# A change to a kernel

A Trainium2 kernel in Tile. Each change is traced through the code before it is run; then its result is given, and at the end why.

## The inputs

From the reference program:

~~~python
D_MODEL = 1024
BATCH = 1
SEQ = 256
DEPTH = 1
N_META = 16
ATTN_HEADS = 4
ATTN_HEAD_DIM = 64
ATTN_VALUE_DIM = 2 * ATTN_HEAD_DIM
ATTN_WIDTH = ATTN_HEADS * ATTN_VALUE_DIM
CONV_WIDTH = D_MODEL - ATTN_WIDTH
CONV_K = 3
MIX_WIDTH = ATTN_WIDTH + CONV_WIDTH
IN_PROJ_WIDTH = 3 * ATTN_WIDTH + 3 * CONV_WIDTH
N_EXPERTS = 16
EC_CAPACITY_FACTOR = 2
D_FF_EXPERT = 2 * D_MODEL
ROPE_THETA = 10000.0
Q_BLOCK = 128
NORM_EPS = 1e-6
N_BRANCHES = 4
BRANCH_WIDTH = 512
D_FF = 4 * D_MODEL
DN_HEADS = 4
DN_HEAD_DIM = 128
DN_CONV = 4
DN_CHUNK = 64
MLA_HEADS = 4
MLA_Q_RANK = 256
MLA_KV_RANK = 128
MLA_NOPE = 128
MLA_ROPE = 64
MLA_V = 128
MLA_QK_DIM = MLA_NOPE + MLA_ROPE
SG_GROUPS = 4
SG_GROUP_DIM = 128
SG_CHUNK = 128
FOX_HEADS = 4
FOX_HEAD_DIM = 128
D_IN = sum(IN_SPLITS)
_drawn_inputs = setup_inputs
def setup_inputs(seed=0):
    out = dict(first_inputs(seed))
    for name, value in second_inputs(seed + 1).items():
        if name != "x":
            out[name + "_2"] = value
    return out
def setup_inputs(seed=0):
    import zlib
    import numpy as np
    out = dict(_drawn_inputs(seed))
    spreads = {}
    factors = {'lambda_q1': 8.0,
     'attn_subln_g': 3.729,
     'ffn_norm_g': 3.964,
     'mla_q_norm_g_2': 6.351,
     'mla_kv_norm_g_2': 3.432,
     'mla_qk_q_g_2': 6.075,
     'mla_qk_k_g_2': 6.016,
     'fox_q_norm_g_2': 4.181,
     'fox_k_norm_g_2': 4.613,
     'dn_out_norm_g_2': 3.466,
     'sg_v_norm_g_2': 4.938,
     'sg_b_s_2': 3.411}
    for name, (base, spread) in spreads.items():
        noise = np.random.default_rng([zlib.crc32(name.encode()), seed]).standard_normal(out[name].shape)
        drawn = base * np.exp(spread * noise) if base else spread * noise
        out[name] = __import__('jax').numpy.asarray(drawn.astype(out[name].dtype))
    for name, factor in factors.items():
        out[name] = (out[name] * factor).astype(out[name].dtype)
    return out
~~~

## The kernel

This version passes the check below. Parts that the changes do not touch are left out, as marked.

~~~python
from contextlib import ExitStack, nullcontext
import numpy as np
import concourse.bass as bass
import concourse.tile as tile
from concourse import mybir
F32 = mybir.dt.float32
F32R = mybir.dt.float32r
BF = mybir.dt.bfloat16
I32 = mybir.dt.int32
AF = mybir.ActivationFunctionType
ALU = mybir.AluOpType
AX = mybir.AxisListType
PSUM = bass.MemoryType.PSUM
EPS = 1e-6
NE = 16
CAP = 34
L1 = 272
TT = ((128, 16), (128, 144), (16, 0))
MR = 48
CONST = {}
def _consts():
    f = np.float32
    out, at = [], 0
    def put(name, a):
        nonlocal at
        a = np.asarray(a, f)
        full = np.zeros((128, a.shape[1]), f)
        full[: a.shape[0]] = a
        CONST[name] = (at, a.shape[1], a.shape[0])
        out.append(full)
        at += a.shape[1]
    i = np.arange(128)
    put("ident", np.eye(128))
    rot = np.zeros((128, 128))
    for b in range(0, 128, 64):
        for j in range(32):
            rot[b + 32 + j, b + j] = -1.0
            rot[b + j, b + 32 + j] = 1.0
    put("rot", rot)
# ... lines 40 to 44 left out
    put("tri", (i[:, None] <= i[None, :]))
    put("ones", np.ones((128, 128)))
    put("iota", np.broadcast_to(np.arange(1, CAP + 1, dtype=f), (128, CAP)))
    return np.concatenate(out, axis=1)
CONSTS1 = _consts()
class Ctx:
    holds = []
def persistent(g, ctx):
    tc, nc = g.tc, g.nc
    g.slots, g.nchunk = [], -1
    g.ws, g.nsplit = [], -1
    g.cst = ctx.enter_context(tc.tile_pool(name="cst", bufs=1))
    g.ident = g.cst.tile([128, 128], F32, name="ident")
# ... lines 58 to 64 left out
def load_ident(g):
    at, n, _ = CONST["ident"]
    g.nc.scalar.dma_start(g.ident, g.I["consts"][:, at : at + n])
def load_const(g, pool, name, tag=None, eng=None):
    at, n, rows = CONST[name]
    t = pool.tile([rows, n], F32, tag=tag or "c_" + name, name="c_" + name)
    (eng or g.nc.sync).dma_start(t, g.I["consts"][:rows, at : at + n])
    return t
class Split:
    def __init__(self, tiles, per, cols):
        self.tiles, self.per, self.cols = tiles, per, cols
    def __getitem__(self, ix):
        p, k = ix[0], ix[1]
        if self.cols:
            lo = ix[2].start
            i = lo // self.per
            return self.tiles[i][p, k, lo - i * self.per : ix[2].stop - i * self.per]
        return self.tiles[k // self.per][(p, k % self.per) + tuple(ix[2:])]
def load(g, src, a, b, loads=1):
    nc = g.nc
    g.nchunk += 1
    pool = g.slots[g.nchunk % len(g.slots)]
    r = pool.tile([128, 2048], F32, tag="raw", name="raw")
    rv = r[:, : a * b].rearrange("p (a b) -> p a b", a=a)
    for i in range(loads):
# ... lines 90 to 98 stand in the diff
    else:
# ... lines 100 to 123 stand in the diff
    r = pool.tile([128, n], F32, tag=tag, name="rs_r")
    ins = nc.vector.tensor_scalar(t[:rows], ss[:rows], 1.0 / width, EPS, op0=ALU.mult, op1=ALU.add)
    nc.gpsimd.tensor_tensor(r[:rows], t[:rows], g.nhalf[:rows, :n], op=ALU.pow)
    return (r, ins) if first else r
def keep_warm(g, n, ins, p):
    z = g.ident.bitcast(BF)
    with g.tc.issue_after(ins.ins):
        for _ in range(n):
            g.nc.tensor.matmul(p[:, :256], z[:, 0:128], z, start=True, stop=True)
def block1(g):
    tc, nc, I = g.tc, g.nc, g.I
    lam_init = 0.8 - 0.6
    tw = dict(reuse_waits="tile")
    p1 = g.cl.enter_context(tc.tile_pool(name="p1", bufs=1))
    cM = ExitStack()
    w = cM.enter_context(tc.tile_pool(name="w_1", bufs=2, side="right"))
    g.ws, g.nsplit = [w], -1
    px = cM.enter_context(tc.tile_pool(name="px", bufs=1, side="right"))
    x2 = p1.tile([MR, 1024], F32, name="x2")
    xin = [g.h[:, 0], g.h[:, 1], x2]
    vec = p1.tile([128, 21], F32, name="vec")
    cw, fg = vec[:, 0:12].rearrange("p (j k) -> p j k", j=3), vec[:, 12:20]
    convh = px.tile([128, 4, L1], F32R, name="convh")
    convl = px.tile([128, 4, L1], F32R, name="convl")
    hT = px.tile([128, 8, L1], F32, name="hT")
    qT = px.tile([128, 4, L1], F32, tag="qT", name="qT")
    kT = px.tile([128, 4, L1], F32, tag="kT", name="kT")
    with ExitStack() as cA:
        sm = cA.enter_context(tc.tile_pool(name="sm1", bufs=4))
        pA = cA.enter_context(tc.tile_pool(name="pA", bufs=1))
        wA = cA.enter_context(tc.tile_pool(name="wA", bufs=2))
        w3 = cA.enter_context(tc.tile_pool(name="w3", bufs=2))
        ps = cA.enter_context(tc.tile_pool(name="psA", bufs=2, space=PSUM))
        pt = cA.enter_context(tc.tile_pool(name="psT", bufs=2, space=PSUM))
        pz = cA.enter_context(tc.tile_pool(name="psZ", bufs=1, space=PSUM))
        pa = cA.enter_context(tc.tile_pool(name="psO", bufs=2, space=PSUM))
# ... lines 160 to 173 stand in the diff
        xh = pA.tile([128, 8, L1], F32R, name="xh")
        xl = pA.tile([128, 8, L1], F32R, name="xl")
        mg = p1.tile([128, 8], F32, name="mg")
        vr = pA.tile([21, 128], F32, name="vr")
        vv = pA.tile([128, 3, 4, 128], F32, name="vv")
        ucv = pA.tile([128, 4, L1 + 2], F32, name="ucv")
        osb = [pA.tile([128, 4, 128], F32, name=f"osb{i}") for i in range(2)]
        osm = pA.tile([128, 128], F32, name="osm")
        R = pA.tile([128, L1], F32, name="R")
        R2 = pA.tile([128, L1], F32, name="R2")
        ones = pA.tile([128, 128], F32, name="ones1")
        zero = wA.tile([128, 128], F32, tag="aT", name="zero")
        nc.vector.memset(zero, 0.0)
        nc.gpsimd.memset(ones, 1.0)
# ... lines 188 to 233 stand in the diff
                    nc.vector.tensor_scalar(
                        dg[i][:rows, :rows], g.ident[:rows, :rows], r[:rows, i : i + 1], None, op0=ALU.mult
                    )
            with tc.issue_after(mm.ins):
                for i, (rows, col) in enumerate(TT):
                    nc.tensor.matmul(p[:, col : col + rows], ones[:rows], dg[i][:rows, :rows], start=True, stop=True)
            nc.vector.tensor_copy(R, p[:, :L1])
            for t in (cos, sin):
                nc.gpsimd.tensor_tensor(t, t, R, op=ALU.mult)
            nc.gpsimd.tensor_tensor(R2, R, R, op=ALU.mult)
            return r
        def rope(dst, p, scale):
            s = w3.tile([128, L1], F32, tag="rs_s", name="rope_s")
            nc.scalar.activation(s, p[:, :L1], AF.Copy, scale=scale)
            rp = pt.tile([128, 512], F32, tag="pt", name="rope_r")
            nc.tensor.matmul(rp[:, :L1], rot, s, start=True, stop=True)
# ... lines 250 to 253 left out
        def softmax_T(s, rows):
# ... lines 255 to 258 left out
            for j in range(2):
                nc.scalar.activation(
                    e[:rows, j], s[:rows, j, :L1], AF.Exp, bias=nm[:rows, j : j + 1], accum_out=sums[:rows, j : j + 1]
# ... lines 262 to 270 left out
            p = pa.tile([128, 512], F32, tag="pt", name="aT_p")
            for kt, (kr, kc) in enumerate(TT):
                nc.tensor.transpose(p[:kr, kt * 128 : kt * 128 + rows], a1[:rows, kc : kc + kr], g.ident[:rows, :rows])
# ... lines 274 to 278 left out
        def attend(h):
            for i, (rows, col) in enumerate(TT[:2]):
                s = pz.tile([128, 2, 512], F32, tag="pz", name="scores")
                for j in range(2):
                    nc.tensor.matmul(
                        s[:rows, j, :L1],
                        qT[64 * j : 64 * j + 64, h, col : col + rows],
                        kT[64 * j : 64 * j + 64, h, :],
# ... lines 287 to 290 left out
                o = pa.tile([128, 512], F32, tag="pt", name="o_p")
                for kt, (kr, kc) in enumerate(TT):
# ... lines 293 to 295 left out
                nc.scalar.activation(osb[i][:, h], o[:rows, :128], AF.Copy)
        def attend_meta():
            s = pz.tile([128, 2, 512], F32, tag="pz", name="scores")
            nc.vector.memset(s[:, :, :L1], 0.0)
            for h in range(4):
                for j in range(2):
                    nc.tensor.matmul(
                        s[32 * h : 32 * h + 16, j, :L1],
                        qT[64 * j : 64 * j + 64, h, 0:16],
                        kT[64 * j : 64 * j + 64, h, :],
# ... lines 306 to 309 left out
            o = pa.tile([128, 512], F32, tag="pt", name="o_p")
            nc.vector.memset(o[:, :128], 0.0)
            for kt, (kr, kc) in enumerate(TT):
# ... lines 313 to 317 left out
            nc.scalar.activation(osm, o[:, :128], AF.Copy)
        def subln(src, n, col, rows):
            sq = wA.tile([128, 4, 128], F32, tag="e", name="osq")[:, :n]
            nc.gpsimd.tensor_tensor(sq, src, src, op=ALU.mult)
            ss = sm.tile([128, 4], F32, tag="oss", name="oss")
            nc.vector.tensor_reduce(ss[:, :n], sq, axis=AX.X, op=ALU.add)
            r = rstd(g, sm, ss[:, :n], 128, n, 128, tag=f"ors{n}")
            nc.vector.tensor_tensor(
                sq, src, r.rearrange("p (h o) -> p h o", o=1).to_broadcast([128, n, 128]), op=ALU.mult
            )
            p = pt.tile([128, 512], F32, tag="pt", name="mixT_p")
            for h in range(n):
                nc.tensor.transpose(p[:, h * 128 : h * 128 + 128], sq[:, h], g.ident)
            pv = p[:, : n * 128].rearrange("p (h t) -> p h t", h=4)[:, :, :rows]
            mh = atth[:, :, col : col + rows]
            nc.scalar.activation(mh, pv, AF.Copy, scale=sub8)
            nc.vector.scalar_tensor_tensor(
                attl[:, :, col : col + rows], pv, sub8, mh.bitcast(F32), op0=ALU.mult, op1=ALU.subtract
            )
        def vblock(b, p):
            s = w3.tile([128, L1], F32, tag="rs_s", name="v_s")
            nc.scalar.activation(s, p[:, :L1], AF.Copy)
            q = pt.tile([128, 512], F32, tag="pt", name="v_p")
            for i, (rows, col) in enumerate(TT):
                nc.tensor.transpose(q[:rows, i * 128 : i * 128 + 128], s[:, col : col + rows], g.ident)
            nc.vector.tensor_tensor(
                vv[:, 0:2, b],
                q[:, 0:256].rearrange("p (a b) -> p a b", a=2),
                r[:, 0:2].rearrange("p (h o) -> p h o", o=1).to_broadcast([128, 2, 128]),
                op=ALU.mult,
# ... lines 348 to 360 stand in the diff
            nc.vector.tensor_copy(vec, p[:, 0:21])
            nc.vector.tensor_scalar(sub8, vec[:, 20:21], 1.0 - lam_init, None, op0=ALU.mult)
            lp = wA.tile([128, 2, 64], F32, tag="e", name="lp")
            nc.vector.tensor_tensor(lp, lamv[:, 0::2], lamv[:, 1::2], op=ALU.mult)
            ls = pA.tile([128, 2], F32, name="ls")
            nc.vector.tensor_reduce(ls, lp, axis=AX.X, op=ALU.add)
            le = pA.tile([128, 2], F32, name="le")
            nc.scalar.activation(le, ls, AF.Exp)
            nc.vector.tensor_tensor(nlam, le[:, 1:2], le[:, 0:1], op=ALU.subtract)
            nc.vector.tensor_scalar(nlam, nlam, -lam_init, None, op0=ALU.add)
        lamv = pA.tile([128, 4, 64], F32, name="lamv")
        kinds = {"q": 0, "k": 512, "v": 1024, "x": 1536, "b": 2048, "c": 2560}
# ... lines 373 to 402 stand in the diff
                    rope(kT[:, b], p, 1.0)
                elif kd == "v":
                    vblock(b, p)
# ... lines 406 to 411 stand in the diff
                    u = ucv[:, b, 1 : L1 + 1]
                    nc.vector.tensor_tensor(u, p[:, :L1], u, op=ALU.mult)
                    nc.gpsimd.tensor_tensor(u, u, R2, op=ALU.mult)
                else:
                    t = w3.tile([128, L1], F32, tag="rs_s", name="cv")
                    nc.scalar.activation(t, ucv[:, b, 0:L1], AF.Copy, scale=cw[:, 0, b : b + 1])
                    for tap in (1, 2):
                        nc.vector.scalar_tensor_tensor(
                            t, ucv[:, b, tap : tap + L1], cw[:, tap, b : b + 1], t, op0=ALU.mult, op1=ALU.add
                        )
                    nc.gpsimd.tensor_tensor(t, t, R, op=ALU.mult)
# ... lines 423 to 433 stand in the diff
    g.Sg = rx.tile([128, 2, 8, 64], F32, name="Sg")
    nc.gpsimd.memset(g.xg, 0.0)
    nc.gpsimd.memset(g.Sg, 0.0)
    g.S = rx.tile([128, 2, 8, CAP], F32R, name="S")
    g.Sm = rx.tile([MR, 8, CAP], F32R, name="Sm")
    g.pos = rx.tile([128, 3, NE], F32, tag="pos", name="pos")
    g.aff = aff = rx.tile([128, 3, NE], F32, tag="aff", name="aff")
    with ExitStack() as c1:
        pB = c1.enter_context(tc.tile_pool(name="pB", bufs=1, **tw))
        po = c1.enter_context(tc.tile_pool(name="psO", bufs=2, space=PSUM, **tw))
        pt = c1.enter_context(tc.tile_pool(name="psR", bufs=4, space=PSUM, **tw))
# ... lines 445 to 447 left out
        nc.vector.tensor_tensor(gw, gw, fg.rearrange("p (k o) -> p k o", o=1).to_broadcast([128, 8, NE]), op=ALU.mult)
        tri = pB.tile([128, 128], BF, name="tri")
        trim = pB.tile([16, MR], BF, name="trim")
        one = pB.tile([128, 128], BF, name="one")
        nc.vector.tensor_copy(tri, trif)
        nc.vector.memset(trim, 0.0)
        nc.vector.tensor_copy(trim[:, 0:16], trif[:16, :16])
        nc.vector.tensor_copy(trim[:, 32:48], trif[:16, :16])
        nc.vector.memset(one, 1.0)
        four = pB.tile([128, NE], F32, name="four")
        nc.vector.tensor_tensor(four, g.ident[:, 0:NE], g.ident[:, 32 : 32 + NE], op=ALU.add)
        for a in (64, 96):
            nc.vector.tensor_tensor(four, four, g.ident[:, a : a + NE], op=ALU.add)
# ... lines 461 to 466 left out
        sqj = pB.tile([128, 256], BF, name="sqj")
        def logits(ds):
            ins = None
            for d in ds[::-1]:
                c = 32 * (d % 4)
                with tc.issue_after(ins.ins) if ins else nullcontext():
                    i = nc.tensor.matmul(lgT[c : c + NE, :L1], gw[:, d], hT[:, d], start=(d < 4), stop=(d > 3))
                ins = ins or i
        for c in range(4):
            cs = slice(c * 256, c * 256 + 256)
            wh, wl = chunk(g, I["w_out"][0][:, cs].rearrange("(k p) f -> p k f", p=128), 8, 256, cols=True)
            for j in range(2):
                d = 2 * c + j
                js = slice(j * 128, j * 128 + 128)
                o = po.tile([128, 512], F32, tag="po", name="wo_p")
                for n, k in enumerate((4, 5, 6, 7, 0, 1, 2, 3)):
                    mh, ml = (atth, attl) if k < 4 else (convh, convl)
                    nc.tensor.matmul(o[:, :L1], wh[:, k, js], mh[:, k % 4], start=(n == 0), stop=False)
                    nc.tensor.matmul(o[:, :L1], wh[:, k, js], ml[:, k % 4], start=False, stop=False)
                    nc.tensor.matmul(o[:, :L1], wl[:, k, js], mh[:, k % 4], start=False, stop=(n == 7))
                nc.vector.tensor_tensor(hT[:, d], o[:, :L1], hT[:, d], op=ALU.add)
            if c:
                logits(((0, 1, 2, 3), (4, 5), (6, 7))[c - 1])
            p = pt.tile([128, 512], F32, tag="pt", name="h_p")
            pm = pt.tile([128, 512], F32, tag="pt", name="hm_p")
            for j in range(2):
                d = 2 * c + j
                hm3 = pB.tile([128, MR], F32, tag="hm3", bufs=2, name="hm3")
                nc.gpsimd.tensor_copy(hm3.rearrange("p (o t) -> p o t", o=3), mb(hT[:, d, 0:16], 3))
                for i, (rows, col) in enumerate(TT[:2]):
                    u = p[:, i * 256 + j * 128 : i * 256 + j * 128 + 128]
                    nc.tensor.transpose(u, hT[:, d, col : col + rows], g.ident)
                nc.tensor.transpose(pm[:MR, j * 128 : j * 128 + 128], hm3, g.ident)
# ... lines 500 to 502 left out
            for i in range(3):
                rows, src = (MR, pm[:MR, :256]) if i == 2 else (128, p[:, i * 256 : i * 256 + 256])
                last = nc.scalar.activation(sqj[:rows], src, AF.Square, accum_out=ss[:rows, i, c : c + 1])
            if c < 3:
                nc.vector.tensor_copy(g.h[:, :, cs], p.rearrange("p (t f) -> p t f", t=2))
                nc.vector.tensor_copy(x2[:, cs], pm[:MR, :256])
        for i, (rows, col) in enumerate(TT):
            ins = nc.tensor.matmul(tok[:rows, i], lgs[:, col : col + rows], four, start=True, stop=True)
        warm(g.W[0], ins)
        cM.close()
        if g.dbg and "h1" in g.dbg:
            nc.sync.dma_start(g.dbg["h1"][0:16], x2[0:16])
# ... lines 515 to 526 left out
        r, ins = rstd(g, pB, ss3, 128, 3, 1024, tag="r3", first=True)
        nc.vector.tensor_reduce(nb, tok, axis=AX.X, op=ALU.max)
        nc.vector.tensor_tensor(z, tok, b3(nb), op=ALU.subtract)
        ins = nc.vector.tensor_tensor(z, z, b3(r), op=ALU.mult)
        with tc.issue_after(ins.ins):
            nc.vector.tensor_copy(g.h[:, :, cs], p.rearrange("p (t f) -> p t f", t=2))
        ins = nc.scalar.activation(aff, z, AF.Exp)
        with tc.issue_after(ins.ins):
            nc.scalar.activation(x2[:, cs], pm[:MR, :256], AF.Copy)
# ... lines 536 to 539 left out
        affT_p = pt.tile([128, 512], F32, tag="pt", name="affT_p")
        for i, (rows, col) in enumerate(TT):
            ins = nc.tensor.transpose(affT_p[:NE, col : col + rows], aff[:rows, i], g.ident[:rows, :rows])
        warm(g.W[1], ins)
        affT = pB.tile([NE, L1], F32, name="affT")
        sel = pB.tile([NE, L1], F32, name="sel")
        selm = pB.tile([NE, MR], F32, name="selm")
        m8 = pB.tile([NE, 8], F32, name="m8")
        for n in range(5):
            src = affT if n else affT_p[:NE, :L1]
            nc.vector.max(m8, src)
# ... lines 551 to 560 stand in the diff
            if i == 2:
                src, rows = selm, MR
            nc.tensor.transpose(p[:rows, i * NE : i * NE + NE], src, g.ident[:NE, :NE])
        st3 = pB.tile([128, 3, NE], BF, name="selT")
        nc.vector.tensor_copy(st3[:MR, 2], p[:MR, 2 * NE : 3 * NE])
        nc.vector.tensor_copy(st3[:, 0:2], p[:, : 2 * NE].rearrange("p (t e) -> p t e", t=2))
        pp = pt.tile([128, 512], F32, tag="pt", name="pos_p")
        nc.tensor.matmul(pp[:MR, 2 * NE : 3 * NE], trim, st3[:16, 2], start=True, stop=True)
        for i in range(2):
# ... lines 570 to 573 left out
            ins = nc.tensor.matmul(o, tri, st3[:, i], start=False, stop=True)
        warm(g.W[2], ins)
        ins = nc.vector.tensor_tensor(
            g.pos[:, 0:2], pp[:, : 2 * NE].rearrange("p (t e) -> p t e", t=2), st3[:, 0:2], op=ALU.mult
        )
        with tc.issue_after(ins.ins):
            nc.vector.tensor_tensor(g.pos[:MR, 2], pp[:MR, 2 * NE : 3 * NE], st3[:MR, 2], op=ALU.mult)
        g.hh, g.hl = [], []
        ph = c1.enter_context(tc.tile_pool(name="hs", bufs=2, side="right", **tw))
        for i in range(2):
            a = rt.tile([128, 1024], F32R, tag=f"hh{i}", name=f"hh{i}")
            b = rt.tile([128, 1024], F32R, tag=f"hl{i}", name=f"hl{i}")
            hs = ph.tile([128, 1024], F32, tag="hs", name="hs")
            with tc.issue_after(late):
                nc.scalar.activation(a, g.h[:, i], AF.Copy, scale=r[:, i : i + 1])
            with tc.issue_after(late):
                nc.scalar.activation(hs, g.h[:, i], AF.Copy, scale=r[:, i : i + 1])
            nc.gpsimd.tensor_tensor(b, hs, a.bitcast(F32), op=ALU.subtract)
            g.hh.append(a)
            g.hl.append(b)
        g.hm = rt.tile([MR, 1024], F32R, tag="hm", name="hm")
        ml = slice(32, 48)
        with tc.issue_after(late):
            nc.scalar.activation(g.hm, x2, AF.Copy, scale=r[:MR, 2:3])
        with tc.issue_after(late):
            nc.scalar.activation(x2[ml], x2[ml], AF.Copy, scale=r[ml, 2:3])
        nc.gpsimd.tensor_tensor(g.hm[ml], x2[ml], g.hm[ml].bitcast(F32), op=ALU.subtract)
def places(g, hf):
    nc = g.nc
    es = slice(hf * 8, hf * 8 + 8)
    io = g.iota.rearrange("p (o c) -> p o c", o=1)
    ps = g.pos[:, :, es].rearrange("p t (e o) -> p t e o", o=1)
    for i in range(3):
        rows = MR if i == 2 else 128
        nc.vector.tensor_tensor(
            g.Sm if i == 2 else g.S[:, i],
            io[:rows].to_broadcast([rows, 8, CAP]),
            ps[:rows, i].to_broadcast([rows, 8, CAP]),
            op=ALU.is_equal,
        )
def weigh(g, hf):
    es = slice(hf * 8, hf * 8 + 8)
    for i in range(2):
        ins = g.nc.gpsimd.tensor_tensor(
            g.Sg[:, i, :, 0:CAP],
            g.S[:, i].bitcast(F32),
            g.aff[:, i, es].rearrange("p (e o) -> p e o", o=1).to_broadcast([128, 8, CAP]),
# ... lines 621 to 623 left out
def gather(g, ps):
    nc = g.nc
    parts = [(h[i], g.S[:, i]) for i in range(2) for h in (g.hh, g.hl)] + [(g.hm, g.Sm)]
    for k in range(8):
        p = ps.tile([128, 512], F32, tag="mt", name="gat_p")
        o = p[:, : 8 * CAP]
        for n, (h, S) in enumerate(parts):
# ... lines 631 to 634 left out
        xg = g.xg[:, k, :, 0:CAP]
        if k % 2:
            nc.scalar.activation(xg, pv, AF.Copy, scale=g.fg[:, k : k + 1])
        else:
            nc.vector.tensor_scalar(xg, pv, g.fg[:, k : k + 1], None, op0=ALU.mult)
def moe(g, pc):
    tc, nc, I = g.tc, g.nc, g.I
    HALF = (slice(0, 64), slice(64, 128))
    with ExitStack() as c:
        wk = c.enter_context(tc.tile_pool(name="wkm", bufs=2))
        ps = c.enter_context(tc.tile_pool(name="psm", bufs=2, space=PSUM))
        def pair(p, x, w, first, last):
            for n in range(2):
                nc.tensor.matmul(p[HALF[n]], x, w[:, n * 512 : n * 512 + 512], start=first, stop=last)
        for e in range(g.NEXP):
            if e == 0:
                places(g, 0)
                gather(g, ps)
                last = weigh(g, 0)
            if e == min(8, g.NEXP - 1):
                with tc.issue_after(last.ins):
                    q2 = params2(g, pc)
            if e == min(10, g.NEXP - 1):
                with tc.issue_after(g.last.ins), tc.issue_after(g.lastv.ins):
                    params2_calc(g, q2, *(ps.tile([128, 512], F32, tag="mt", name="ws_p") for _ in range(2)))
            sT_p = ps.tile([128, 512], F32, tag="mt", name="sT_p")
            for i in range(2):
                for n in range(2):
                    nc.tensor.matmul(
                        sT_p[HALF[n], i * 128 : i * 128 + 128], g.Sg[:, i, e % 8], g.ident, start=True, stop=True
# ... lines 665 to 667 left out
            hT = wk.tile([128, 16, 64], F32, tag="hT", bufs=1, name="hT")
            for fh in range(2):
                for nm, weights in (("g", I["w_gate"]), ("u", I["w_up"])):
                    p = ps.tile([128, 512], F32, tag="p" + nm, bufs=1, name="p" + nm)
                    for kq in range(4):
                        w = load(
# ... lines 674 to 688 left out
                    pt = ps.tile([128, 512], F32, tag="mt", name="gT_p")
                    for j in range(4):
                        js = slice(j * 128, j * 128 + 128)
                        nc.tensor.transpose(pt[:, js], s[:, js], g.ident)
                    if nm == "g":
                        sl = wk.tile([128, 512], F32, tag="sl", name="sl")
                        nc.scalar.activation(sl, pt, AF.Silu)
                    else:
                        h = hT[:, fh * 8 : fh * 8 + 8].rearrange("p (n j) c -> p j n c", n=2)
                        pv, sv = (x.rearrange("p (j n c) -> p j n c", j=4, n=2) for x in (pt, sl))
                        nc.vector.tensor_tensor(h, sv, pv, op=ALU.mult)
            if e == 7:
                places(g, 1)
                gather(g, ps)
                last = weigh(g, 1)
            py = ps.tile([128, 512], F32, tag="py", bufs=2, name="py")
            for q in range(8):
                w = load(g, I["w_down"][0, e, q * 256 : (q + 1) * 256].rearrange("(k p) f -> p k f", p=128), 2, 1024)
                for kk in range(2):
                    K = q * 2 + kk
                    pair(py, hT[:, K], w[:, kk], K == 0, K == 15)
            ys = wk.tile([128, 512], F32, tag="s", name="ys")
            g.last = nc.scalar.activation(ys, py, AF.Copy)
            for i in range(2):
                pn = [ps.tile([128, 512], F32, tag="mt", name="cmb_p") for _ in range(2)]
# ... lines 714 to 722 left out
def _consts2():
    f = np.float32
    out, at = [], 0
    def put(name, a):
        nonlocal at
        a = np.asarray(a, f)
        CONST[name] = (at + CONSTS1.shape[1], a.shape[1], 128)
        out.append(np.broadcast_to(a, (128, a.shape[1])))
        at += a.shape[1]
# ... lines 732 to 747 left out
def params2(g, pool):
    nc, I = g.nc, g.I
    q = Ctx()
    dma = nc.sync.dma_start
    def row(name, src, n):
        t = pool.tile([128, n], F32, name="r_" + name)
        dma(t, src.broadcast_to([128, n]))
        return t
    q.inv = load_const(g, pool, "inv")
    q.tri0 = load_const(g, g.rt, "tri", tag="hh1")
    q.rows = g.rt.tile([98, 128], F32, tag="hl0", name="p_rows")
# ... lines 759 to 761 left out
    def vec(src):
        n = src.shape[0]
        dma(q.rows[q.n : q.n + n], src)
# ... lines 765 to 791 left out
    q.half = pool.tile([128, 2, 128], F32, name="half")
# ... lines 793 to 797 left out
def params2_calc(g, q, pw, pw2):
# ... lines 799 to 801 left out
    nc.tensor.transpose(pw[:, 0:98], q.rows, g.ident[:98, :98])
# ... lines 803 to 805 left out
    for gi in range(4):
        nc.tensor.transpose(pw2[:, gi * 128 : gi * 128 + 128], q.sgw[:, gi], g.ident)
    nc.vector.tensor_tensor(q.wsT, v4(pw2), mb(q.tri0), op=ALU.mult)
    nc.gpsimd.memset(q.half, 0.0)
    for c in range(2):
        nc.gpsimd.memset(q.half[64 * c : 64 * c + 64, c], 1.0)
# ... lines 812 to 820 left out
    c3 = float(np.float32(rest - c2))
    for c in (c1, c2, c3):
# ... lines 823 to 829 left out
def hb(ap, n=4):
    rows = ap.shape[0]
    return ap.rearrange("p (h o) -> p h o", o=1).to_broadcast([rows, n, 128])
def mb(ap, n=4):
    rows, c = ap.shape
    return ap.rearrange("p (o c) -> p o c", o=1).to_broadcast([rows, n, c])
def v4(ap, n=4):
    return ap.rearrange("p (h c) -> p h c", h=n)
BANK = dict(pj="pj", ml="pj", tr="pt", dl="pd", sg="pt", at="pa", ao="pa")
BANK["as"] = "pa"
BANKS = dict(pj=3, pt=2, pd=1, pa=2)
# ... lines 841 to 844 left out
def block2(g, q):
    tc, nc, I = g.tc, g.nc, g.I
    TS = [slice(0, 128), slice(128, 256)]
# ... lines 848 to 851 left out
    with ExitStack() as c0:
        sm = c0.enter_context(tc.tile_pool(name="sm2", bufs=3, **tw))
        raw_pool(g, c0, "raw_2", g.RAW2, side="right", **tw)
        g.ws, g.nsplit = [c0.enter_context(tc.tile_pool(name="w_2", bufs=4, side="right", **tw))], -1
# ... lines 856 to 858 left out
        px = c1.enter_context(tc.tile_pool(name="px2", bufs=1, **tw))
        cP = ExitStack()
        pq = {tag: cP.enter_context(tc.tile_pool(name=tag + "2", bufs=n, space=PSUM)) for tag, n in BANKS.items()}
        def bank(role, name):
            tag = BANK[role]
            return pq[tag].tile([128, 512], F32, tag=tag, name=name)
        xh = px.tile([128, 8, 256], F32R, name="x2h")
        xl = px.tile([128, 8, 256], F32R, name="x2l")
        def to_T(hn, gain, xh, xl, ptp):
            done = []
            for k in range(8):
                p = ptp("nT_p")
                for t in range(2):
                    nc.tensor.transpose(p[:, TS[t]], hn[t][:, k * 128 : (k + 1) * 128], g.ident)
                a = nc.scalar.activation(xh[:, k], p[:, :256], AF.Copy, scale=gain[:, k : k + 1])
                b = nc.vector.scalar_tensor_tensor(
                    xl[:, k], p[:, :256], gain[:, k : k + 1], xh[:, k].bitcast(F32), op0=ALU.mult, op1=ALU.subtract
                )
                done.append((a, b))
# ... lines 878 to 882 left out
        for n in range(2):
            ns = slice(n * 512, n * 512 + 512)
            for t in range(2):
                z = tn.tile([128, 512], BF, tag="z", name="f_z")
                e = nc.vector if n and t else nc.gpsimd
                hold1 = e.tensor_tensor(ys[t][:, ns], g.h[:, t, ns], fg[:, ns], op=ALU.mult)
# ... lines 889 to 895 left out
        hold2 = nc.vector.scalar_tensor_tensor(ms[:, 1], ms[:, 0], EPS, ms[:, 1], op0=ALU.mult, op1=ALU.add)
# ... lines 897 to 907 left out
        hv = {"1": hold1, "2": hold2, "3": hold4, "0": None}
        ha = {"1": getattr(g, "last", None), "2": hold3, "0": None}
        g.holds = [(ha[x], hv[y], nc.vector) for x, y in zip(*str(g.NH).split("9"))]
        to_T(hn, q.n1, xh, xl, lambda nm: bank("tr", nm))
        cN.close()
        W = I["w_in_2"][0]
# ... lines 914 to 931 left out
        def proj_A(col, n, done, ticks=g.TK):
            for c in range(0, n, 256):
                wh, wl = chunk(g, W[:, col + c : col + c + 256].rearrange("(k p) f -> p k f", p=128), 8, 256, cols=True)
                for j in range(2):
                    p = bank("pj", "pA_p")
                    o = p[:, :256]
                    js = slice(j * 128, j * 128 + 128)
# ... lines 939 to 944 left out
        def proj_B(col, n):
            ps = [bank("pj", "pB_p") for _ in range(2)]
            for kh in range(2):
                wh, wl = chunk(
# ... lines 949 to 960 left out
        pm = c1.enter_context(tc.tile_pool(name="mg2", bufs=1))
        mg = pm.tile([128, 8, 256], F32, name="merged")
        at, end = CONST["tri"][0], CONST["inv"][0]
        cs = pm.tile([128, end - at], F32, name="consts")
# ... lines 965 to 970 left out
        pD = c1.enter_context(tc.tile_pool(name="pD", bufs=1))
# ... lines 972 to 978 left out
        def slot(tag, shape, dt=F32):
# ... lines 980 to 987 left out
        def row_rstd(x, n, width, norm):
            sq = junk(width)
# ... lines 990 to 1011 left out
        qT = pD.tile([128, 4, 256], F32, tag="sC", name="dn_qT")
        kT = pD.tile([128, 4, 256], F32, tag="sA", name="dn_kT")
# ... lines 1014 to 1028 left out
        def delta():
# ... lines 1030 to 1042 left out
            for t in range(2):
                nc.tensor.matmul(gp[:, t * 4 : t * 4 + 4], q.bt, gg[:, t], start=True, stop=True)
                nc.tensor.matmul(gp[:, 8 + t * 4 : 12 + t * 4], q.bo, gg[:, t], start=True, stop=True)
                for c in range(2):
                    at = 16 + 8 * t + 4 * c
# ... lines 1048 to 1062 left out
            kd = pD.tile([128, 2, 4, 128], F32, name="kd")
# ... lines 1064 to 1180 left out
            for c in range(4):
# ... lines 1182 to 1208 left out
                for h in range(4):
                    hs = slice(h * 128, h * 128 + 128)
# ... lines 1211 to 1282 left out
        def latent_c():
            ml.cTh = slot("vn", [128, 3, 256], F32R)
            ml.cTl = slot("gu", [128, 3, 256], F32R)
            for t in range(2):
                y = heads("hml", "ml_y").rearrange("p h c -> p (h c)")[:, :384]
                ss = sm.tile([128, 2], F32, tag="ml_ss", name="ml_ss")
                src = abk[t][:, 8:392]
# ... lines 1290 to 1307 left out
        def latent_q():
            ml.qnT = slot("fq", [128, 4, 256])
            ml.qrT = slot("fB0", [128, 2, 256])
            wh, wl = chunk(g, I["mla_w_uq_2"][0].rearrange("(k p) f -> p k f", p=128), 2, 768)
# ... lines 1312 to 1332 left out
        def latent_k():
# ... lines 1334 to 1336 left out
            wh, wl = chunk(g, I["mla_w_ukv_2"][0].rearrange("(k p) f -> p k f", p=128), 1, 1024)
            for t in range(2):
# ... lines 1339 to 1353 left out
                sq = junk(128)
# ... lines 1355 to 1382 left out
        def fox_qk(col, dst, gn):
            ps = proj_B(col, 512)
# ... lines 1385 to 1390 left out
        def fox_v():
            ps = proj_B(4552, 256)
            for t in range(2):
                nc.scalar.activation(fx.v[:, t, 0:2], v4(ps[t][:, :256], 2), AF.Copy)
            ps = proj_B(4808, 260)
# ... lines 1396 to 1430 left out
        def spatial_v():
            sg.v = slot("vn", [128, 2, 4, 128])
            ps = proj_B(3016, 512)
# ... lines 1434 to 1476 left out
        def merge(br, a, b):
            bh, bl = br
            def branch(i, dq):
                wh, wl = chunk(
                    g, I["w_branch_2"][0, i, :, dq * 256 : dq * 256 + 256].rearrange("(k p) f -> p k f", p=128), 4, 256, cols=True
                )
                for j in range(2):
                    js = slice(j * 128, j * 128 + 128)
# ... lines 1485 to 1536 left out
        bb = new_branch()
# ... lines 1538 to 1540 left out
        ps = proj_B(1536, 512)
# ... lines 1542 to 1559 left out
        pj = c4.enter_context(tc.tile_pool(name="pj4", bufs=4 - g.PT, space=PSUM))
        ptn = c4.enter_context(tc.tile_pool(name="pt4", bufs=g.PT, space=PSUM))
        with ExitStack() as c3:
            po = c3.enter_context(tc.tile_pool(name="po", bufs=1, space=PSUM))
            acc = [[po.tile([128, 512], F32, name=f"wo2_{t}{n}") for n in range(2)] for t in range(2)]
            for kc in range(4):
                wh, wl = chunk(
                    g, I["w_out_2"][0, kc * 256 : kc * 256 + 256].rearrange("(k p) f -> p k f", p=128), 2, 1024
                )
                order = [(t, n, kk) for kk in range(2) for t in range(2) for n in range(2)]
# ... lines 1570 to 1586 left out
        if True:
# ... lines 1588 to 1593 left out
                keep_warm(g, g.W[4], ins, ptn.tile([128, 512], F32, tag="pt", name="warm"))
            done = to_T(
                [g.h[:, t] for t in range(2)], q.n2, fh, fl, lambda nm: ptn.tile([128, 512], F32, tag="pt", name=nm)
# ... lines 1597 to 1601 left out
            def ff1(f):
                wh, wl = chunk(g, I["w_ff1_2"][0, :, f * 256 : f * 256 + 256].rearrange("(k p) f -> p k f", p=128), 8, 256, cols=True)
                hs = []
                for j in range(2):
                    js = slice(j * 128, j * 128 + 128)
# ... lines 1607 to 1621 left out
            hs = ff1(0)
# ... lines 1623 to 1632 left out
            for f in range(16):
# ... lines 1634 to 1636 left out
                wh, wl = chunk(g, I["w_ff2_2"][0, f * 256 : f * 256 + 256].rearrange("(k p) f -> p k f", p=128), 2, 1024)
                order = [(j, t, n) for j in range(2) for t in range(2) for n in range(2)]
# ... lines 1639 to 1648 left out
                hs = nxt
# ... lines 1650 to 1654 left out
def body(tc, I, out, dbg=None, hin=None, nexp=NE, N1=12, N2=4, N3=2, W=1445102400, NH=112290033, HF=24, PT=2, LEAD=2, NA=0, TK=3, FP=1, SB=2, RAW2=3, H1=1, W0=16060600):
# ... lines 1656 to 1658 left out
    g.NH, g.HF, g.PT, g.LEAD, g.NA, g.TK, g.FP, g.first = NH, HF, PT, LEAD, NA, TK, FP, None
    g.tc, g.nc, g.I, g.out, g.dbg, g.NEXP, g.BRB = tc, tc.nc, I, out, dbg, nexp, 1
# ... lines 1661 to 1696 left out
def kernel(**inputs):
# ... lines 1698 to 1700 left out
    arrays, I = {}, {}
    for name in _INS + ["consts"]:
        a = CONSTS if name == "consts" else np.ascontiguousarray(inputs[name])
        arrays[f"in_{name}_dram"] = a
        I[name] = nc.dram_tensor(f"in_{name}_dram", a.shape, mybir.dt.from_np(a.dtype), kind="ExternalInput").ap()
# ... lines 1706 to 1710 left out
~~~

## The check

Each version is built for the chip and then run in the instruction-level simulator with its race detector on. The run must end, and the outputs must be finite and agree with the reference within bounds. A version can fail by a data race, a semaphore race, a deadlock, NaN or inf, wrong values, a read of memory that it has not written, or a refusal by the build. The simulator fills memory that was never written with NaN and refuses most reads of bytes that still belong to an earlier tile. Tile gives a tile its slot at its first write; tiles of one tag take their slots in the order in which the code first writes them, while other ready work may be reordered; a deadlock over slots is found when the kernel is built. The race detector takes semaphore waits and drains, with what follows from them, as order. Queue order serves between TensorE's matmuls and transposes, except in the row-tile case below; on another engine it does not order a compute instruction's write after an earlier compute instruction's read, whatever the distance. It also counts as data races, when nothing orders them, two engines on one PSUM bank and 32-partition quadrant, reads included; two matmuls from different row tiles of one tiling mode into one bank and quadrant; and two Pool instructions in which different Q7 cores both read or both write the same 16 partitions, the cores being counted from each operand's start partition. A wait on an engine's compute instruction covers its earlier compute instructions. Most reads of SBUF or PSUM bytes last written under another tensor's name are refused, padding included.

## Change 1, to the kernel above

~~~diff
--- before.py
+++ after.py
@@ -90,9 +90,8 @@
         ks = slice(i * a // loads, (i + 1) * a // loads)
         nc.sync.dma_start(rv[:, ks], src[:, ks])
     return rv
-def chunk(g, src, a, b, cols=False, loads=1):
-    nc = g.nc
-    rv = load(g, src, a, b, loads)
+def chunk(g, src, a, b, cols=False, rv=None):
+    rv = load(g, src, a, b) if rv is None else rv
     if cols:
         n, per = 2, b // 2
         xs = [rv[:, :, i * per : i * per + per] for i in range(2)]
@@ -100,24 +99,21 @@
         per = max(1, a // 2)
         n = a // per
         xs = [rv[:, i * per : i * per + per] for i in range(n)]
-    hs, ls = [], []
-    for x in xs:
-        aa, bb = x.shape[1], x.shape[2]
-        g.nsplit += 1
-        w = g.ws[g.nsplit % len(g.ws)]
-        h = w.tile([128, 1024], F32R, tag="wh", name="wh")[:, : aa * bb].rearrange("p (a b) -> p a b", a=aa)
-        l = w.tile([128, 1024], F32R, tag="wl", name="wl")[:, : aa * bb].rearrange("p (a b) -> p a b", a=aa)
-        ha, hv, ve = g.holds.pop(0) if g.holds else (None, None, nc.vector)
-        with g.tc.issue_after(ha.ins) if ha else nullcontext():
-            if ha == hv != None:
-                nc.vector.tensor_copy(h, x)
-            else:
-                g.lastw = nc.scalar.activation(h, x, AF.Copy)
-        with g.tc.issue_after(hv.ins) if hv else nullcontext():
-            ve.tensor_tensor(l, x, h.bitcast(F32), op=ALU.subtract)
-        hs.append(h)
-        ls.append(l)
+    hs, ls = zip(*(split(g, x)[:2] for x in xs))
     return Split(hs, per, cols), Split(ls, per, cols)
+def split(g, x):
+    nc = g.nc
+    aa, bb = x.shape[1], x.shape[2]
+    g.nsplit += 1
+    w = g.ws[g.nsplit % len(g.ws)]
+    h = w.tile([128, 1024], F32R, tag="wh", name="wh")[:, : aa * bb].rearrange("p (a b) -> p a b", a=aa)
+    l = w.tile([128, 1024], F32R, tag="wl", name="wl")[:, : aa * bb].rearrange("p (a b) -> p a b", a=aa)
+    ha, hv, ve = g.holds.pop(0) if g.holds else (None, None, nc.vector)
+    with g.tc.issue_after(ha.ins) if ha else nullcontext():
+        a = nc.scalar.activation(h, x, AF.Copy)
+    with g.tc.issue_after(hv.ins) if hv else nullcontext():
+        b = ve.tensor_tensor(l, x, h.bitcast(F32), op=ALU.subtract)
+    return h, l, a, b
 def rstd(g, pool, ss, rows, n, width, tag="rs", first=False):
     nc = g.nc
     t = pool.tile([128, n], F32, tag=tag + "t", name="rs_t")
@@ -160,14 +156,18 @@
         mgr = wA.tile([8, 128], F32, tag="aT", name="mgr")
         load_ident(g)
         nc.sync.dma_start(xin[0], I["x"][0, 0:128])
+        nc.scalar.dma_start(x2[0:16], I["meta_tokens"])
+        nc.sync.dma_start(xin[1], I["x"][0, 128:256])
         nc.scalar.dma_start(mgr, I["mix_norm_g"][0].rearrange("(k p) -> k p", p=128))
-        nc.sync.dma_start(xin[1], I["x"][0, 128:256])
-        nc.scalar.dma_start(x2[0:16], I["meta_tokens"])
+        w_in = I["w_in"][0].rearrange("(k p) f -> p k f", p=128)
+        w0 = load(g, w_in[:, :, 0:256], 8, 256, 2)
+        w1 = load(g, w_in[:, :, 512:768], 8, 256)
+        c3 = pA.tile([128, 128 + 2 * L1], F32, name="c3")
+        at = CONST["rot"][0]
+        nc.sync.dma_start(c3, I["consts"][:, at : at + 128 + 2 * L1])
         gw = p1.tile([128, 8, NE], F32, name="gw")
-        nc.scalar.dma_start(gw, I["w_router"][0].rearrange("(k p) e -> p k e", p=128))
-        trif = load_const(g, p1, "tri", eng=nc.scalar)
-        g.iota = load_const(g, p1, "iota", eng=nc.scalar)
-        c3 = pA.tile([128, 128 + 2 * L1], F32, name="c3")
+        trif = p1.tile([128, 128], F32, name="c_tri")
+        g.iota = p1.tile([128, CAP], F32, name="c_iota")
         rot, cos, sin = c3[:, 0:128], c3[:, 128 : 128 + L1], c3[:, 128 + L1 :]
         sub8 = pA.tile([128, 1], F32, name="sub8")
         nlam = pA.tile([128, 1], F32, name="nlam")
@@ -188,46 +188,72 @@
         nc.gpsimd.memset(ucv[:, :, 0:1], 0.0)
         nc.gpsimd.memset(ucv[:, :, L1 + 1 :], 0.0)
         zp = pz.tile([128, 2, 512], F32, tag="pz", name="ptx")
-        pk = [pool.tile([128, 512], F32, tag="pt", name="ptx") for pool in (pt, pt, pa, pa)]
-        pk += [zp[:, 0], zp[:, 1]] + [ps.tile([128, 512], F32, tag="ps", name="ptx") for _ in range(2)]
+        pk = [ps.tile([128, 512], F32, tag="ps", name="ptx") for _ in range(2)]
+        pk += [pool.tile([128, 512], F32, tag="pt", name="ptx") for pool in (pt, pt, pa, pa)]
+        pk += [zp[:, 0], zp[:, 1]]
         for _ in range(g.W0[0]):
             nc.tensor.matmul(pk[7][:, :256], zero.bitcast(BF)[:, :128], zero.bitcast(BF), start=True, stop=True)
+        sq = pA.tile([128, 1024], BF, name="sqx")
+        ssx = pA.tile([128, 3], F32, name="ssx")
+        nc.gpsimd.memset(ssx, 0.0)
+        sq0 = nc.scalar.activation(sq, xin[0], AF.Square, accum_out=ssx[:, 0:1])
+        def turn(i):
+            rows, col = TT[i]
+            for k in range(8):
+                nc.tensor.transpose(
+                    pk[k][:, col : col + rows], xin[i][:rows, k * 128 : (k + 1) * 128], g.ident[:rows, :rows]
+                )
+        turn(0)
         pm = pk[6]
         mgt = nc.tensor.transpose(pm[:, 504:512], mgr, g.ident[:8, :8])
         nc.vector.tensor_copy(mg, pm[:, 504:512])
-        sq = pA.tile([128, 1024], BF, name="sqx")
-        ssx = pA.tile([128, 3], F32, name="ssx")
-        nc.gpsimd.memset(ssx, 0.0)
-        nc.scalar.activation(sq, xin[0], AF.Square, accum_out=ssx[:, 0:1])
-        for i, (rows, col) in ((0, TT[0]), (2, TT[2])):
-            for k in range(8):
-                with tc.issue_after(mgt.ins):
-                    nc.tensor.transpose(
-                        pk[k][:, col : col + rows], xin[i][:rows, k * 128 : (k + 1) * 128], g.ident[:rows, :rows]
-                    )
-        rows, col = TT[1]
-        for k in range(8):
-            nc.tensor.transpose(pk[k][:, col : col + rows], xin[1][:, k * 128 : (k + 1) * 128], g.ident)
-            a = nc.scalar.activation(xh[:, k], pk[k][:, :L1], AF.Copy, scale=mg[:, k : k + 1])
-            lastl = nc.vector.scalar_tensor_tensor(
+        turn(2)
+        turn(1)
+        last = sq0, None
+        def one_after(eng, fn):
+            nonlocal last
+            with tc.issue_after(last[eng].ins) if last[eng] else nullcontext():
+                ins = fn()
+            last = (ins, last[1]) if eng == 0 else (last[0], ins)
+        def xsplit(k):
+            one_after(0, lambda: nc.scalar.activation(xh[:, k], pk[k][:, :L1], AF.Copy, scale=mg[:, k : k + 1]))
+            one_after(1, lambda: nc.vector.scalar_tensor_tensor(
                 xl[:, k], pk[k][:, :L1], mg[:, k : k + 1], xh[:, k].bitcast(F32), op0=ALU.mult, op1=ALU.subtract
-            )
-            if k == 3:
-                ins, g.holds = lastl, [(a, None, nc.gpsimd)]
-        g.holds.append((ins, ins, nc.vector))
-        last = a, lastl
+            ))
+        def keep(k):
+            if k % 2:
+                one_after(1, lambda: nc.vector.tensor_copy(hT[:, k], pk[k][:, :L1]))
+            else:
+                one_after(0, lambda: nc.scalar.activation(hT[:, k], pk[k][:, :L1], AF.Copy))
+        def wsplit(i):
+            nonlocal last
+            g.holds = [(last[0], last[1], nc.vector)]
+            h, l, a, b = split(g, w0[:, 4 * i : 4 * i + 4])
+            last = a, b
+            return h, l
+        for k in (0, 1, 2, 3):
+            xsplit(k)
+        w0a = wsplit(0)
+        for k in (0, 1):
+            keep(k)
+        for k in (4, 5, 6, 7):
+            xsplit(k)
+        w0b = wsplit(1)
+        w0 = Split([w0a[0], w0b[0]], 4, False), Split([w0a[1], w0b[1]], 4, False)
+        def square(i):
+            rows = TT[i][0]
+            one_after(0, lambda: nc.scalar.activation(
+                sq[:rows], xin[i][:rows], AF.Square, accum_out=ssx[:rows, i : i + 1]
+            ))
         def token_norm(mm):
-            with tc.issue_after(last[0].ins):
-                for i in (1, 2):
-                    rows = TT[i][0]
-                    ins = nc.scalar.activation(sq[:rows], xin[i][:rows], AF.Square, accum_out=ssx[:rows, i : i + 1])
-            with tc.issue_after(ins.ins):
-                for k in (6, 0, 2, 4):
-                    nc.scalar.activation(hT[:, k], pk[k][:, :L1], AF.Copy)
+            keep(2)
+            keep(3)
+            square(1)
+            square(2)
+            for k in (5, 7, 4, 6):
+                keep(k)
             p = pt.tile([128, 512], F32, tag="pt", name="R_p")
             with tc.issue_after(last[1].ins):
-                for k in (7, 1, 3, 5):
-                    nc.vector.tensor_copy(hT[:, k], pk[k][:, :L1])
                 r = rstd(g, pA, ssx, 128, 3, 1024, tag="rx")
                 dg = [wA.tile([128, 128], F32, tag=t, name="r_dg") for t in ("e", "e", "aT")]
                 for i, (rows, col) in enumerate(TT):
@@ -348,13 +374,16 @@
             )
             nc.vector.tensor_scalar(vv[:16, 2, b], q[:16, 256:384], r[:16, 2:3], None, op0=ALU.mult)
         def small_loads():
-            at = CONST["rot"][0]
-            nc.sync.dma_start(c3, I["consts"][:, at : at + 128 + 2 * L1])
             nc.sync.dma_start(vr[0:12], I["conv_w"][0].rearrange("j (k p) -> (j k) p", p=128))
             nc.sync.dma_start(vr[12:20], I["ffn_norm_g"][0].rearrange("(k p) -> k p", p=128))
             nc.sync.dma_start(vr[20:21], I["attn_subln_g"])
             for i, n in enumerate(("lambda_q1", "lambda_k1", "lambda_q2", "lambda_k2")):
                 nc.sync.dma_start(lamv[:, i], I[n].broadcast_to([128, 64]))
+        def late_loads():
+            nc.sync.dma_start(gw, I["w_router"][0].rearrange("(k p) e -> p k e", p=128))
+            for t, n in ((trif, "tri"), (g.iota, "iota")):
+                at, cols, rows = CONST[n]
+                nc.sync.dma_start(t, I["consts"][:rows, at : at + cols])
         def small_math():
             p = pt.tile([128, 512], F32, tag="pt", name="vec_p")
             nc.tensor.transpose(p[:, 0:21], vr, g.ident[:21, :21])
@@ -373,30 +402,40 @@
         order = [(kd, hf) for hf in range(2) for kd in "qkv"] + [(kd, hf) for hf in range(2) for kd in "cxb"]
         for kd, hf in order:
             base = kinds[kd] + hf * 256
-            first = (kd, hf) == order[0]
-            wh, wl = chunk(
-                g,
-                I["w_in"][0][:, base : base + 256].rearrange("(k p) f -> p k f", p=128),
-                8,
-                256,
-                cols=not first,
-                loads=2 if first else 1,
-            )
-            if first:
+            nth = order.index((kd, hf))
+            if nth == 0:
+                wh, wl = w0
+                pq = [ps.tile([128, 512], F32, tag="ps", name="proj_p") for _ in range(2)]
+                for half in range(2):
+                    for w, x in ((wh, xh), (wh, xl), (wl, xh)):
+                        for j in range(2):
+                            for k in range(4 * half, 4 * half + 4):
+                                ins = nc.tensor.matmul(
+                                    pq[j][:, :L1], w[:, k, j * 128 : j * 128 + 128], x[:, k],
+                                    start=(k == 0 and w is wh and x is xh), stop=(k == 7 and w is wl),
+                                )
+                r = token_norm(ins)
+            else:
+                wh, wl = chunk(g, w_in[:, :, base : base + 256], 8, 256, cols=True, rv=w1 if nth == 1 else None)
+            if nth == 3:
                 small_loads()
-            if (kd, hf) == order[1]:
+            if nth == 5:
+                late_loads()
+            if nth == 4:
                 small_math()
             for j in range(2):
                 b = hf * 2 + j
-                p = ps.tile([128, 512], F32, tag="ps", name="proj_p")
-                js = slice(j * 128, j * 128 + 128)
-                terms = [(k, w, x) for k in range(8) for w, x in ((wh, xh), (wh, xl), (wl, xh))]
-                if first:
-                    terms.sort(key=lambda t: (t[1] is wl, t[2] is xl))
-                for n, (k, w, x) in enumerate(terms):
-                    ins = nc.tensor.matmul(p[:, :L1], w[:, k, js], x[:, k], start=(n == 0), stop=(n == 23))
-                if first and j == 0:
-                    r = token_norm(ins)
+                if nth == 0:
+                    p = pq[j]
+                else:
+                    p = ps.tile([128, 512], F32, tag="ps", name="proj_p")
+                    js = slice(j * 128, j * 128 + 128)
+                    for k in range(8):
+                        for w, x in ((wh, xh), (wh, xl), (wl, xh)):
+                            nc.tensor.matmul(
+                                p[:, :L1], w[:, k, js], x[:, k], start=(k == 0 and x is xh and w is wh),
+                                stop=(k == 7 and w is wl),
+                            )
                 if kd == "q":
                     rope(qT[:, b], p, 0.125)
                 elif kd == "k":
@@ -406,6 +445,11 @@
                     attend(b)
                     if b == 3:
                         attend_meta()
+                        atth = px.tile([128, 4, L1], F32R, tag="qT", name="atth")
+                        attl = px.tile([128, 4, L1], F32R, tag="kT", name="attl")
+                        subln(osm.rearrange("p (o c) -> p o c", o=1), 1, 0, 16)
+                        for i in range(2):
+                            subln(osb[i], 4, TT[i][1], 128)
                 elif kd == "c":
                     nc.scalar.activation(ucv[:, b, 1 : L1 + 1], p[:, :L1], AF.Copy)
                 elif kd == "x":
@@ -423,11 +467,6 @@
                     nc.vector.tensor_tensor(t, p[:, :L1], t, op=ALU.mult)
                     nc.scalar.activation(convh[:, b], t, AF.Copy)
                     nc.vector.tensor_tensor(convl[:, b], t, convh[:, b].bitcast(F32), op=ALU.subtract)
-        atth = px.tile([128, 4, L1], F32R, tag="qT", name="atth")
-        attl = px.tile([128, 4, L1], F32R, tag="kT", name="attl")
-        subln(osm.rearrange("p (o c) -> p o c", o=1), 1, 0, 16)
-        for i in range(2):
-            subln(osb[i], 4, TT[i][1], 128)
     g.nslot2 and raw_pool(g, g.cl, "raw_l", g.nslot2, **tw)
     g.rx = rx = g.cl.enter_context(tc.tile_pool(name="rx", bufs=1, **tw))
     g.xg = rx.tile([128, 8, 8, 64], F32, name="xg")
@@ -551,10 +590,8 @@
             if n == 4:
                 nc.vector.memset(m8[:, CAP - 32 :], -1.0)
             nc.vector.match_replace(affT, m8, src, -1.0)
-        nc.vector.tensor_scalar(sel, affT, 0.0, None, op0=ALU.is_lt)
-        nc.vector.tensor_scalar(
-            selm.rearrange("p (o t) -> p o t", o=3), mb(affT[:, 0:16], 3), 0.0, None, op0=ALU.is_lt
-        )
+        nc.scalar.activation(sel, affT, AF.Relu, scale=-1.0)
+        nc.scalar.activation(selm.rearrange("p (o t) -> p o t", o=3), mb(affT[:, 0:16], 3), AF.Relu, scale=-1.0)
         p = pt.tile([128, 512], F32, tag="pt", name="sel_p")
         for i, (rows, col) in enumerate(TT):
             src = sel[:, col : col + rows]
~~~

### Trace

**Step 1. The diff, hunk by hunk.**
- `chunk`/`split`: the loop body becomes `split`, which returns `h, l, a, b`; `g.lastw` and the `ha == hv` branch go; `rv` may be passed in. Tags `wh`, `wl`, `raw`.
- Loads: x2, xin[1], `w0`, `w1` and `c3` move early; `gw`, `trif` and `g.iota` become bare tiles.
- PSUM: `pk` is reordered over pools psA, psT, psO and psZ. Transposes go through `turn`; evacuation through `xsplit`, `keep`, `wsplit` and `square`, chained by `one_after`.
- `small_loads` loses c3; `late_loads` is new.
- Projection loop: new matmul order for nth 0, `rv=w1` at nth 1. `small_loads` at nth 3, `small_math` at nth 4, `late_loads` at nth 5.
- `subln` and `atth`/`attl` move into the b == 3 branch.
- `sel` and `selm` become ScalarE Relu.

**Step 2. `split` and the weight slots.** `wsplit(0)` takes `w0[:, 0:4]`, shape [128, 4, 256], which is 1024 elements and fills a `wh` tile. `wsplit(1)` takes `w0[:, 4:8]`. Pool w_1 has two slots per tag, so both halves fit before any release. The next splits come at nth 1, after the nth 0 matmuls in the code. `g.holds = [(last[0], last[1], nc.vector)]` is popped once per call, so nothing stays behind. `w0 = Split(...), Split(...)` rebinds the name only after both `wsplit` calls. In block 2 the holds pair `ha` entries (`g.last`, `hold3`) with `hv` entries (`hold1`, `hold2`, `hold4`), so no printed pair is equal and the removed branch has no caller there. Whether a left-out line reads `g.lastw` is not visible.

**Step 3. The bases of the early loads.** `order[0]` is ("q", 0), base 0, matching `w_in[:, :, 0:256]`. `order[1]` is ("k", 0), base 512, matching `512:768`. With `cols=True`, `w1` is cut into two [128, 8, 128] views. The indices agree.

**Step 4. PSUM slots: can the first projection starve?** The banks are 2 + 2 + 2 + 2 = 8. `pk[0]` and `pk[1]` hold psA's two slots. The `pq` tiles need them free; their readers are `xsplit(0)`, `xsplit(1)`, `keep(0)` and `keep(1)`, all ahead of the matmuls and none waiting on a `pq` result. `R_p` needs `pk[2]`, read last by `keep(2)` at the top of `token_norm`; `rope_r` needs `pk[3]`, read last by `keep(3)`. The psO and psZ tiles are freed by `keep(4)` to `keep(7)`, before the first attend. The chain on ScalarE runs in code order: `keep(2)`, `square(1)`, `square(2)`, `keep(4)`, `keep(6)`. VectorE runs `keep(3)`, `keep(5)`, `keep(7)`, then rstd. No edge points backwards, so no cycle appears.

**Step 5. Shared banks in evacuation.** `xsplit(k)` and `keep(k)` read one bank from ScalarE and VectorE. The PSUM page of the Trainium skill counts even read against read as a collision per bank and quadrant. Tile serializes two engines on one bank within a tensor, and each `pk` entry is such a tensor (`pk[6]` and `pk[7]` are separate banks of zp). `mgt` puts columns 504:512 in `pk[6]`, clear of 0:272; the copy to `mg` is ordered against `turn(2)` by the same tracking.

**Step 6. Accumulation at nth 0.** Half 0, (wh, xh), j=0, k=0 starts `pq[0]`; j=1, k=0 starts `pq[1]`, a different bank. A middle trip, half 1, (wh, xl), k=4, has neither flag. The last, (wl, xh), k=7, stops. Each bank gets 24 matmuls and one start. The loop name `w` overwrites the pool variable, but `g.ws = [w]` already holds the pool, and no printed later line of block1 uses it.

**Step 7. Squares and moved constants.** `ssx` is zeroed before `sq0`, and columns 1 and 2 are filled before rstd. `c3` is loaded before `token_norm` and `rope`. `gw`, `trif` and `iota` are written at nth 5, before the router stage reads `gw` and `trif` and before `places` reads `iota`.

**Step 8. Who writes what `small_math` produced, and who reads it first?** It writes `vec`, `sub8` and `nlam`. The order is nth 0 q0, 1 k0, 2 v0, 3 q1, 4 k1, 5 v1, then c, x, b from 6.
- `cw` is read in the c, x, b group: "b" at nth 8 is after nth 4.
- `sub8` is read in `subln` at nth 5, b == 3: after nth 4.
- `nlam` is the differential weight. At nth 2 the branch runs `vblock(b, p)` and then `attend(b)` for b = 0 and 1, two iterations before `small_math` at nth 4. Before the change, `small_math` ran at `order[1]`, ahead of nth 2.

Does attend read `nlam`? The body of `softmax_T` is partly left out. What is printed: two score maps `s[:rows, j]` are exponentiated into `e[:rows, j]` with separate sums, and one array `a1[:rows, kc : kc + kr]`, of width L1, is transposed. `o_p` then has one 128-column result, which `nc.scalar.activation(osb[i][:, h], o[:rows, :128], AF.Copy)` stores with no scale. `subln` uses only `r` and `sub8`. So the two maps are joined before the transpose, in `softmax_T`, and `nlam` is the only printed tile that carries the learned lambda. Its read therefore falls in `attend(0)`, at nth 2.

At that trip even `ls`, `le` and `lamv` have no writer in the code: `small_loads` is called at nth 3. Tile derives a dependency from accesses already traced, so a later write becomes a write after the read, not a source for it. Heads 0 and 1 read `nlam` before any write of it, on every schedule.

**Step 9. `subln` moved.** `atth` and `attl` take tags qT and kT of a one-buffer pool. The last readers, `attend(3)` and `attend_meta`, precede the first `subln` write, and `c`, `x`, `b` read neither. That reuse holds.

**Step 10. Relu selection.** After `match_replace`, chosen entries are -1 and the rest positive softmax values. Relu(-x) gives 1 for -1 and 0 for a positive value, as `is_lt` did. ScalarE takes the SBUF operands and a step-0 input dimension; `sel` and `selm` are fully written.

**Step 11. Weighing.** The slots, banks, accumulation flags and selection hold. The fault is the order of `small_math` against `attend(0)`: `nlam` is consumed at nth 2 and first written at nth 4. It does not depend on timing. The expected first report is a read of unwritten memory. If it were not refused there, the NaN fill would spread through heads 0 and 1. The remaining doubt is that the reading line itself is left out.

Verdict before the run: it reads memory that it has not written, or goes out of bounds (chance of passing: 5 in 100).

### Result

The version read memory that it had not written, or went out of bounds.

~~~text
RuntimeError: Attempt to read data for sbuf tensor nlam_125 (id: 24) accessed memory that's uninitialized
~~~

## Trying a fix

Step 8 already found this fault: the `nlam_125` of the message is the tile `nlam`, which the code first writes in `small_math` at nth 4. The repair has to put that call ahead of nth 2, and `small_loads` ahead of it.

~~~diff
--- before.py
+++ after.py
@@ -418,9 +418,9 @@
             else:
                 wh, wl = chunk(g, w_in[:, :, base : base + 256], 8, 256, cols=True, rv=w1 if nth == 1 else None)
-            if nth == 3:
+            if nth == 1:
                 small_loads()
             if nth == 5:
                 late_loads()
-            if nth == 4:
+            if nth == 2:
                 small_math()
             for j in range(2):
~~~

At nth 1 `small_loads` fills `vr` and `lamv`; at nth 2 `small_math` writes `nlam` before the j loop reaches `attend(0)`. `vec` and `sub8` stay ahead of their readers. The new risk is slot order: `vec_p` and `lp` now take tags `pt` and `e` earlier, but their former users finish without needing `small_math`. The read stopped the run early, so a race or wrong value later could still show; passing is likelier. Chance of passing: 83 in 100.

The patched version passed the check.

The run confirms that writing `nlam` ahead of `attend(0)` is enough for the check; the patched version was not run on a chip. The patch cures the fault. It gives up two trips of the deferral each for `small_loads` and `small_math`, which still run one trip later than before the change. The two moved calls were tested only together. The try says that the call has to come ahead of nth 2, which is stricter than needed: it need only come ahead of `attend(0)`, and the patch makes it within nth 2, before the j loop. The patch also moves more than the fault asks: only the loads of `lamv` and the lines that lead to `nlam` are needed that early, since `sub8` is first read at nth 5 and `cw` at nth 8. Moving only those lines was not tried.

## Why change 1 failed

The rule, that `nlam` may not be read here before it is written, comes from the check and the message; Tile takes dependencies in traced order, so a later write cannot feed an earlier read. Before the change `small_math()` ran at `order[1]`, before any `attend`.

A chip would be harmed too (not run): by the code's order, heads 0 and 1 would be weighted with whatever bytes `nlam` happened to hold.

The trace in hindsight. The forecast before the run was right, and step 8 decided it. A phrase of step 1 is false: of the four helpers that it lists under evacuation, only `xsplit` and `keep` read the `pk` banks. `wsplit` splits weights that lie in SBUF and is ordered through `g.holds`, not `one_after`; `square` reads `xin`, which is in SBUF too. The conclusion is unaffected.

Step 8 placed the read in `softmax_T` from left-out lines; the message settles that the tile is read unwritten, without naming the reader. Step 2 left open whether an unseen line reads `g.lastw`; the patched version passed without that name being set in `split`, so its removal did no harm in the check. The counts in steps 4 and 6 hold: 8 banks, 24 matmuls per bank.

To carry over. When a change moves writes later in the code, list each tile that they write and find its first read, including reads through helper functions such as the attention step; the write must come earlier in the code than that read.
